# A change to a kernel

A Trainium2 kernel in raw Bass. Each change is traced through the code before it is run; then its result is given, and at the end why.

## The inputs

From the reference program:

~~~python
D_MODEL = 1024
BATCH = 1
SEQ = 256
DEPTH = 2
GRID_W = 64
CTX_LEN = 256
N_MIXERS = 2
EXPAND = 2
D_INNER = EXPAND * D_MODEL
HG_HEAD_DIM = 128
HG_HEADS = D_INNER // HG_HEAD_DIM
HG_CHUNK = 32
N_HG_LAYERS = (DEPTH + 1) // 2
MLA_NOPE_DIM = 128
MLA_ROPE_DIM = 64
MLA_V_DIM = 128
MLA_HEADS = D_INNER // MLA_V_DIM
MLA_Q_RANK = D_MODEL // 4
MLA_KV_RANK = D_MODEL // 8
MLA_SCALE = (MLA_NOPE_DIM + MLA_ROPE_DIM) ** -0.5
N_MLA_LAYERS = DEPTH // 2
ROPE_THETA = 10000.0
ROPE_AXIS_DIM = MLA_ROPE_DIM // 2
Q_BLOCK = 128
NORM_EPS = 1e-6
N_Q_HEADS = 8
N_KV_HEADS = 2
HEAD_DIM = 64
Q_PER_KV = N_Q_HEADS // N_KV_HEADS
ATTN_WIDTH = N_Q_HEADS * HEAD_DIM
KV_WIDTH = N_KV_HEADS * HEAD_DIM
WINDOW = 128
BLOCK = 128
ROPE_BASE = 10000.0
POOL_GROUPS = 4
POOL_GROUP_DIM = 64
POOL_WIDTH = POOL_GROUPS * POOL_GROUP_DIM
POOL_WINDOWS = (2, 4, 8, 16)
FOURIER_GROUPS = 4
FOURIER_GROUP_DIM = 64
FOURIER_WIDTH = FOURIER_GROUPS * FOURIER_GROUP_DIM
N_BRANCHES = 3
D_FF = 2816
def setup_inputs(seed=0):
    out = dict(first_inputs(seed))
    for name, value in second_inputs(seed + 1).items():
        if name != "x":
            out[name + "_2"] = value
    return out
def setup_inputs(seed=0):
    import zlib
    import numpy as np
    out = dict(_drawn_inputs(seed))
    spreads = {}
    factors = {'mla_qa_norm': 2.774,
     'ctx_2': 4.292,
     'norm_mix_2': 8.0,
     'norm_ffn_2': 8.0,
     'attn_sink_2': 8.0,
     'pool_scale_2': 8.0}
    for name, (base, spread) in spreads.items():
        noise = np.random.default_rng([zlib.crc32(name.encode()), seed]).standard_normal(out[name].shape)
        drawn = base * np.exp(spread * noise) if base else spread * noise
        out[name] = __import__('jax').numpy.asarray(drawn.astype(out[name].dtype))
    for name, factor in factors.items():
        out[name] = (out[name] * factor).astype(out[name].dtype)
    return out
~~~

## The kernel

This version passes the check below. Parts that the changes do not touch are left out, as marked.

~~~python
import concourse.bass as bass
from concourse import mybir
from contextlib import ExitStack, contextmanager
import numpy as np
D = 1024
KT = D // 128
CTX = 256
LAT = 256
T = CTX + LAT
NG = T // 128
EPS = 1e-6
HG_HEADS = 16
PAIRS = HG_HEADS // 2
PC = 2 * T
UNITS = PC // 128
LEVELS = 7
MLA_HEADS = 16
# ... lines 18 to 31 left out
def raised(n):
    return n + 1
class Steps:
# ... lines 35 to 41 left out
    def link(self, ins):
        self.mark(ins)
        self.settle()
# ... lines 45 to 60 left out
        self.stages, self.count, self.loads = {}, 0, [0] * len(loaded)
# ... lines 62 to 117 left out
def build(nc, w, const, out):
    F32, I32 = mybir.dt.float32, mybir.dt.int32
    ALU, ACT, AX = mybir.AluOpType, mybir.ActivationFunctionType, mybir.AxisListType.X
    V, S, PE = nc.vector, nc.scalar, nc.tensor
    ctx = ExitStack()
    with ctx:
# ... lines 124 to 127 left out
        ps = ctx.enter_context(nc.psum_tensor("ps", [128, 8, 512], F32))[:, :, :]
        STAT = 7
        def view(ap, *dims, at=0):
            return bass.AP(ap.tensor, ap.offset + at, [list(ap.ap[0])] + [list(d) for d in dims])
# ... lines 132 to 134 left out
        hT = sb("hT", KT * T).rearrange("p (k t) -> p k t", k=KT)
        ring_mem = sb("ring_mem", Ring.WORDS)
        ident = sb("ident", 128)
        ones = sb("ones1024", 128)
        VEC = 520
        vecs = sb("vecs", VEC)
        COND, PRE, POST, MIX, FFN, FINAL, OG, QAG, KVG, PSC, ADAB, MODB, CONV = (
# ... lines 142 to 161 left out
        at = Place()
# ... lines 163 to 165 left out
        at = Place()
        oz = at(HG_HEADS * T).rearrange("p (h t) -> p h t", h=HG_HEADS)
# ... lines 168 to 172 left out
        Qw, Kw, Tw = at(2 * PC), at(2 * PC), at(2 * PC)
# ... lines 174 to 177 left out
        kTw = kT_flat.rearrange("p (d u k) -> p d u k", d=2, u=UNITS)
# ... lines 179 to 183 left out
        o_sq = k_sum.rearrange("p (h t) -> p h t", h=2)
# ... lines 185 to 187 left out
        at = Place()
# ... lines 189 to 206 left out
        at = Place()
        brT = at(8 * T).rearrange("p (k t) -> p k t", k=8)
        yT = at(8 * T).rearrange("p (k t) -> p k t", k=8)
        q_raw = yT[:, 0:4, :]
        k_at = at.at
        kb = at(T)
# ... lines 213 to 229 left out
        amask = at(256).rearrange("p (g t) -> p g t", g=2)
# ... lines 231 to 245 left out
        at = Place()
# ... lines 247 to 252 left out
        at = Place(up_free)
# ... lines 254 to 277 left out
        unpacked, moved, lv_full, lv_free, merged = (
            sem("unpacked"), sem("moved"), sem("lv_full"), sem("lv_free"), sem("merged"))
        kt_full, kt_free, st_full, st_ready, o_full, o_squared, ms_full, rt_ready, o_ready = (
            sem("kt_full"), sem("kt_free"), sem("st_full"), sem("st_ready"), sem("o_full"), sem("o_squared"),
            sem("ms_full"), sem("rt_ready"), sem("o_ready"))
        y_kept, x_added, half_full = sem("y_kept"), sem("x_added"), sem("half_full")
# ... lines 284 to 369 left out
        def whole_tensor(pe, name, n, at=0):
# ... lines 371 to 380 left out
        def norm_vector(dve, st, name, n, at=0):
# ... lines 382 to 385 left out
        def normed_vector(name, src, c0, c1, at=0):
# ... lines 387 to 437 left out
        def modulate_scalar(act, name, shift, halves):
            act.wait_ge(coef_ready, coef_no[name] + 1)
            for k in range(8):
                act.wait_ge(normed, sq_base[name] + k + 1)
                for c in halves:
                    cols = slice(c * 256, c * 256 + 256)
                    S.activation(hT[:, k, cols], hT[:, k, cols], ACT.Identity, scale=coef[:, k, c:c + 1],
                                 bias=shift[:, k, c:c + 1]).then_inc(h_ready, 1)
        def modulate_part_scalar(act, name, part, shift, cols, c):
            act.wait_ge(coef_ready, coef_no[name] + 1)
            for k in range(8):
                act.wait_ge(normed, sq_base[name + part] + k + 1)
                S.activation(hT[:, k, cols], hT[:, k, cols], ACT.Identity, scale=coef[:, k, c:c + 1],
                             bias=shift[:, k, c:c + 1]).then_inc(h_ready, 1)
# ... lines 452 to 463 left out
        eps = sb("eps", 1)
# ... lines 465 to 475 left out
        def strip(name, j, k):
            return ring.slot(name, j).rearrange("p (k n) -> p k n", k=k)
# ... lines 478 to 480 left out
        def _(sp):
# ... lines 482 to 494 left out
            def mod_load(i, h):
                name, l, group = mod_tiles(i, h // 2)
                k0 = h % 2 * 4
# ... lines 498 to 553 left out
            def late_load(n):
                m, q = divmod(n, 4)
                if n == 0:
                    sp.wait_ge(strips_used, ring.stages["up0"]["first"] + FT)
# ... lines 558 to 602 left out
        def ada_group_tensor(pe, t):
            for j in range(4):
                if t == 0:
                    ring.wait_loaded(pe, "ada0", j, 0)
                    wj = strip("ada0", j, 2)
# ... lines 608 to 616 left out
                elif j == 1:
# ... lines 618 to 620 left out
        def hg_mods_tensor(pe, i, idx):
            halves_at, turns_at = mod_steps(i)
            if idx in halves_at:
                h = halves_at.index(idx)
# ... lines 625 to 630 stand in the diff
            elif idx in turns_at:
                s_ = turns_at.index(idx)
                mod_turn_tensor(pe, mod_number(i, s_), mod_bank(i, s_))
        def nth(i, j):
            return i * 4 + (j - 3)
        def hg_parts(j):
            wj = strip("hg_in", j, 8)
            return wj[:, 0:4, 0:128], wj[:, 4:8, 0:128], wj[:, 0:4, 128:256], wj[:, 4:8, 128:256]
        def hg_seven_tensor(pe, i, idx, between=None):
# ... lines 640 to 674 left out
        def hg_project_tensor(pe, i, idx):
# ... lines 676 to 687 left out
            elif idx >= 6:
                pe.wait_ge(dve_freed, idx - 5)
            bank = ps[:, idx % 2, :]
            wj = strip("hg_in", j, 8)
# ... lines 692 to 710 left out
        def wait_projected(eng, i, idx):
            if idx % 2:
                eng.wait_ge(strips_used, ring.stages["hg_in"]["first"] + i * 5 + (idx + 1) // 2)
            else:
                eng.wait_ge(proj_full, i + idx // 2 + 1)
        LV = (3, 4)
# ... lines 717 to 728 stand in the diff
            h = 1 << term >> 1
            w_ = 64
            for b in range(2):
                if term:
                    pe.wait_ge(lv_free, i * 16 + 2 * term + b - 1)
                for u in range(4 * b, 4 * b + 4):
                    for c in range(0, 128, w_):
                        if term == 0:
                            q0, queries = c, q_st[:, u * 128 + c:u * 128 + c + w_]
                        elif h < w_:
                            q0, queries = c, view(Qw, (2 * h, w_ // (2 * h)), (PC + h, 2), (1, h), at=u * 128 + c)
                        else:
                            q0 = c ^ h
                            at_ = u * 128 + q0 + (PC if q0 & h else 0)
                            queries = Qw[:, at_:at_ + w_]
                        keys = (K_c if term else k_sum)[:, u * 128 + c:u * 128 + c + w_]
                        mm = PE.matmul(ps[c:c + w_, LV[b], (u % 4) * 128 + q0:(u % 4) * 128 + q0 + w_], keys, queries, start=True, stop=True)
                mm.then_inc(lv_full, 1)
        def hg_turn_tensor(pe, i):
            pe.wait_ge(merged, i * LEVELS + LEVELS)
            for n in range(4):
                if n >= 2:
                    pe.wait_ge(kt_free, i * 4 + n - 1)
                d, half = divmod(n, 2)
                for u in range(4):
                    c = d * PC + (half * 4 + u) * 128
                    mm = PE.transpose(ps[:, KTB[n % 2], u * 128:u * 128 + 128], Kw[:, c:c + 128], ident)
                mm.then_inc(kt_full, 1)
        def hg_states_tensor(pe, i):
            pe.wait_ge(kt_free, i * 4 + 4)
            pe.wait_ge(moved, i + 1)
            pe.wait_ge(lv_free, i * 16 + 16)
            for s in range(3):
                for hd in range(2):
                    for d in range(2):
                        g = CHAIN[d][s]
                        mm = PE.matmul(ps[:, STB[s], (hd * 2 + d) * 128:(hd * 2 + d) * 128 + 128],
                                       kTw[:, 1 - d, hd * 4 + g, :], v_w[:, g, hd * 128:hd * 128 + 128], start=True, stop=True)
                mm.then_inc(st_full, 1)
        def hg_out_tensor(pe, i):
            pe.wait_ge(st_ready, i + 1)
            for hd in range(2):
                for g in range(4):
# ... lines 772 to 778 left out
                        parts.append((St[:, 0, hd, back, :], Qw[:, u * 128:u * 128 + 128]))
                    for n, (a, b) in enumerate(parts):
                        mm = PE.matmul(dst, a, b, start=n == 0, stop=n == len(parts) - 1)
                mm.then_inc(o_full, 1)
        def hg_mean_tensor(pe, i):
            for hd in range(2):
                pe.wait_ge(o_squared, i * 2 + hd + 1)
                PE.matmul(ps[:, MSB[hd], :], ones, o_sq[:, hd, :], start=True, stop=True).then_inc(ms_full, 1)
        def hg_core_after(pe, i, idx, diagonal=False):
            if idx == 0 and diagonal:
                hg_scores_tensor(pe, i, 0)
            if idx < 7:
                hg_scores_tensor(pe, i, idx + 1)
            if idx == 7:
# ... lines 793 to 795 left out
            if idx == 9:
                hg_out_tensor(pe, i)
                hg_mean_tensor(pe, i)
        def hg_close_tensor(pe, done, ready):
            for j in range(4):
                ring.wait_loaded(pe, "hg_out", j, 0)
                k0 = done if j < 3 else 0
                for k in range(k0, 16):
                    if j == 0:
                        ready(k)
                    mm = PE.matmul(ps[:, j, :], strip("hg_out", j, 16)[:, k, :], oz[:, k, :], start=k == 0, stop=k == 15)
                strip_used(mm)
            for h in range(2):
                lo = CTX - CTX * h
                for j in range(4):
                    ring.wait_loaded(pe, "hg_out", j, 1)
                    if h == 1:
                        pe.wait_ge(y_kept, j + 1)
                    for k in range(16):
                        if h == 1 and j == 3 and k == 4:
                            whole_tensor(pe, "mla_pre_a", LAT, at=CTX)
                        if h == 1 and j == 0 and k == 8:
                            pe.wait_ge(y_kept, 5)
                            quarters_tensor(pe, "hg_post_a", lambda k: y_sq[:, k, CTX:T], LAT)
                        if h == 1 and j == 0 and k == 12:
                            whole_tensor(pe, "hg_post_a", LAT, at=CTX)
                        mm = PE.matmul(ps[:, 4 - 4 * h + j, 0:256], strip("hg_out", j, 16)[:, k, :], oz[:, k, lo:lo + 256],
# ... lines 823 to 827 left out
                    if j == 2:
                        pe.wait_ge(y_kept, 6)
                        quarters_tensor(pe, "mla_pre_a", lambda k: hT[:, k, CTX:T], LAT)
        def mla_close_tensor(pe):
            early = MLA_HEADS - 2
            def product(t, j, k0, k1):
                for k in range(k0, k1):
                    if t == 1 and j == 1 and k == 4:
                        whole_tensor(pe, "mix0_a", CTX)
                    mm = PE.matmul(ps[:, 4 - 4 * t + j, 0:LAT], strip("mla_out", j, 16)[:, k, :], ozm[:, k, :], start=k == 0, stop=k == 15)
# ... lines 838 to 847 left out
            pe.wait_ge(pv_kept, raised(PAIRS - 1))
# ... lines 849 to 852 left out
            pe.wait_ge(pv_kept, raised(PAIRS))
            for j in range(2):
                strip_used(product(0, j, early, 16))
            for t in range(2):
                for j in range(2 - 2 * t, 4):
# ... lines 858 to 861 left out
                    if t == 1 and j == 0:
                        pe.wait_ge(y_kept, 13)
                        quarters_tensor(pe, "mix0_a", lambda k: hT[:, k, 0:CTX], CTX)
        def wait_strip_f(eng, l, f):
            eng.wait_ge(strips_used, ring.stages[f"up{l}"]["first"] + f + 1)
        def wait_strip(eng, name, j, t):
            s = ring.stages[name]
            eng.wait_ge(strips_used, t * s["slots"] + (s["first"] + j + 1))
        def mla_in_tensor(pe):
# ... lines 871 to 880 left out
            pe.wait_ge(y_kept, 11)
# ... lines 882 to 893 left out
            pe.wait_ge(y_kept, 12)
            def read_gates(t):
                for j in range(4):
                    n = 4 * t + j
                    ring.wait_loaded(pe, "mla_z", j, t)
                    if n >= 2:
                        pe.wait_ge(z_kept, raised(n - 1))
# ... lines 901 to 1003 left out
        def mla_mix_tensor(pe, u):
            pe.wait_ge(pt_kept, raised(u + 1))
# ... lines 1006 to 1012 left out
        def mla_turn_tensor(pe, u):
            pe.wait_ge(p_ready, u + 1)
            for hd in range(2):
                if u:
                    pe.wait_ge(*((pt_kept, raised(u)) if hd == 0 else (k_turned, u)))
# ... lines 1018 to 1020 left out
        def mla_values_tensor(pe, p):
# ... lines 1022 to 1025 left out
            pe.wait_ge(pv_kept, raised(p))
# ... lines 1027 to 1046 left out
        def att_banks(u):
            return 2 + 2 * (u % 2)
        def att_out(j):
            return 7 if j % 2 == 0 else 0
        def att_scores_tensor(pe, l, u):
            b = base(l)
            j, g = att_units(l)[u]
            bank = att_banks(u)
            if u >= 2:
                pe.wait_ge(s_exp, b["unit"] + u - 1)
            elif u == 1:
# ... lines 1058 to 1060 left out
            head = lambda h2: slice(h2 * 64, h2 * 64 + 64)
            if g == 0:
                for gc in range(2):
                    for h2 in range(2):
                        mm = PE.matmul(ps[:, bank + h2, gc * CTX:gc * CTX + CTX], q_raw[head(h2), j, gc * 128:gc * 128 + 128],
                                       kb[head(h2), 0:CTX], start=True, stop=True)
            else:
                q0 = CTX * (1 - l) + (g - 2) * 128
                for h2 in range(2):
                    PE.matmul(ps[:, bank + h2, :], q_raw[head(h2), j, q0:q0 + 128], kb[head(h2), :], start=True, stop=False)
                for h2 in range(2):
                    mm = PE.matmul(ps[:, bank + h2, (5 - g) * 128:(5 - g) * 128 + 128], ident, amask[:, g - 2, :],
                                   start=False, stop=True)
            mm.then_inc(s_full, 1)
        def in_tensor(pe, l):
            b = base(l)
            c0 = CTX * l
            n, groups = T - c0, range(2 * l, NG)
            name = f"in{l}"
            ring.wait_loaded(pe, name, 0, 0)
            wj = strip(name, 0, 8)
# ... lines 1082 to 1093 left out
            def queries(j, lo, hi):
                if j % 2 == 0:
                    ring.wait_loaded(pe, name, 1 + j // 2, 0)
                wq = strip(name, 1 + j // 2, 8)
# ... lines 1098 to 1113 left out
            if l == 0:
                pe.wait_ge(y_kept, 20)
# ... lines 1116 to 1144 left out
            PE.matmul(ps[:, 2, 0:LAT], rotb, kb[:, CTX:T], start=True, stop=True).then_inc(rot_full, 1)
            PE.matmul(ps[:, 3, 0:LAT], rotb, q_raw[:, 0, lat], start=True, stop=True).then_inc(rot_full, 1)
# ... lines 1147 to 1166 left out
        def attend_tensor(pe, l, between):
            b = base(l)
            units = att_units(l)
            head = lambda h2: slice(h2 * 64, h2 * 64 + 64)
            def values(u):
# ... lines 1172 to 1176 left out
                nk, nq, q0 = (2, 256, 0) if g == 0 else (4, 128, g * 128)
# ... lines 1178 to 1245 left out
        def merge_tensor(pe, l):
# ... lines 1247 to 1255 left out
            for s in range(MS):
# ... lines 1257 to 1282 left out
                k0, k1 = ((4, 6), (6, 8), (0, 4))[i]
# ... lines 1284 to 1398 left out
        def down_tensor(pe, l):
# ... lines 1400 to 1408 left out
            for j in range(4):
                ring.wait_loaded(pe, name, j, 0)
                wj = strip(name, j, FT)
                for k in range(FT):
                    if j == 0:
                        pe.wait_ge(hid_ready, raised(FT * l + k + 1))
# ... lines 1415 to 1454 left out
        def _(pe):
# ... lines 1456 to 1465 left out
            for n, rows in enumerate(VROWS):
                bank, col = (6, at_) if n < 5 else (4, 0)
                mm = PE.transpose(ps[:, bank, col:col + rows], v_in[n][0:rows, :], ident[0:rows, 0:rows])
                at_ += rows
            mm.then_inc(vec_turned, 1)
            norm_tensor(pe, "hg_pre", lambda k: hT[:, k, :], ones, T)
# ... lines 1472 to 1490 left out
                    hg_mods_tensor(pe, i, idx)
            with pe.Fori(1, PAIRS - 1) as i:
                hg_turn_all(i)
            hg_turn_all(PAIRS - 1)
            pe.wait_ge(act_freed, PAIRS * 6)
            EARLY = HG_HEADS - 2
            early = iter([(j, k) for j in range(2) for k in range(EARLY - 2)] + [(j, k) for j in range(2) for k in (EARLY - 2, EARLY - 1)]
                         + [(2, k) for k in range(EARLY)])
            def early_out(count):
                for _ in range(count):
                    j, k = next(early)
                    if k == 0:
                        ring.wait_loaded(pe, "hg_out", j, 0)
                        if j == 0:
                            pe.wait_ge(o_ready, raised(EARLY - 2))
                    if j == 0 and k == EARLY - 2:
                        pe.wait_ge(o_ready, raised(EARLY))
                    PE.matmul(ps[:, j, :], strip("hg_out", j, 16)[:, k, :], oz[:, k, :], start=k == 0, stop=False)
            early_out(6)
            for idx, count in enumerate((4, 4, 4, 4, 2, 0, 2, 2, 0, EARLY)):
                hg_core_after(pe, PAIRS - 1, idx, True)
                early_out(count)
            def o_heads(k):
                if k >= EARLY:
                    pe.wait_ge(o_ready, raised(k + 1))
            hg_close_tensor(pe, EARLY, o_heads)
# ... lines 1517 to 1528 left out
            norm_tensor(pe, "final_b", lambda k: hT[:, k, 128:256], ones, 128)
            final_tensor(pe, "_b")
        def hg_project_scalar(act, i, idx):
# ... lines 1532 to 1534 left out
            first_turn = isinstance(i, int) and i == 0
            if idx < 4:
# ... lines 1537 to 1541 left out
                S.activation(k_st[:, d, m * T:m * T + T], bank, ACT.Sigmoid, scale=-1.0).then_inc(act_freed, 1)
# ... lines 1543 to 1546 left out
            else:
                S.activation(v_st[:, 2 * m:2 * m + 2, :], bank, ACT.Copy).then_inc(act_freed, 1)
# ... lines 1549 to 1551 left out
        def hg_one_scalar(act, i, j):
            act.wait_ge(one_full, nth(i, j))
            if j == 0:
                act.wait_ge(o_full, raised(i * 2 - 2))
            else:
                act.wait_ge(whole_ready, nth(i, j - 1))
            S.activation(P1_hg, ps[:, 0, 0:256], ACT.Copy).then_inc(one_kept, 1)
        def hg_seven_scalar(act, i, j):
            act.wait_ge(seven_full, nth(i, j))
            S.activation(P57_hg[:, 256:512], ps[:, 1, 256:512], ACT.Copy).then_inc(seven_kept, 1)
        def hg_two_scalar(act, i, j):
# ... lines 1563 to 1568 left out
            S.activation(hg_part(j, 0, 256), ps[:, 0, 0:256], ACT.Copy).then_inc(two_kept, 1)
        def hg_five_scalar(act, i, j):
            act.wait_ge(five_full, nth(i, j))
            S.activation(P57_hg[:, 0:256], ps[:, 1, 0:256], ACT.Copy).then_inc(five_kept, 1)
        def hg_signed_scalar(act, i, j):
            act.wait_ge(whole_ready, nth(i, j))
            if j in (0, 3):
                S.activation(k_st[:, 1 - j // 3, :], hg_whole[j], ACT.Sigmoid, scale=-1.0).then_inc(act_freed, 1)
# ... lines 1577 to 1585 left out
        def hg_keys_scalar(act, i, term):
            if term == 1:
                act.wait_ge(unpacked, i + 1)
            else:
                act.wait_ge(merged, i * LEVELS + term - 1)
            h = 1 << (term - 1)
            S.activation(view(K_c, (2 * h, PC // (2 * h)), (h, 2), (1, h)), comb(Kw, h), ACT.Copy).then_inc(kc_ready, 1)
        def hg_mods_scalar(act, i, idx):
            if idx in mod_steps(i)[1]:
                s_ = mod_steps(i)[1].index(idx)
                mod_keep_scalar(act, mod_number(i, s_), mod_bank(i, s_), mod_used, mod_halves(i) + (2 * s_ + 2))
        def hg_turn_scalar(act, i):
            for n in range(4):
                act.wait_ge(kt_full, i * 4 + n + 1)
                d, half = divmod(n, 2)
                S.activation(kTw[:, d, half * 4:half * 4 + 4, :], ps[:, KTB[n % 2], :], ACT.Copy).then_inc(kt_free, 1)
        def hg_square_scalar(act, i):
            for hd in range(2):
                act.wait_ge(o_full, raised(i * 2 + hd + 1))
                S.activation(o_sq[:, hd, :], ps[:, OB[hd], :], ACT.Square).then_inc(o_squared, 1)
        def hg_mean_scalar(act, i):
            for hd in range(2):
                act.wait_ge(ms_full, i * 2 + hd + 1)
                S.activation(hg_root[hd], ps[:, MSB[hd], :], ACT.Sqrt, bias=eps, scale=8.0).then_inc(rt_ready, 1)
        hg_root = (root, rstd)
        def post_scalar(act, name, first, sq, lo):
            def src(k):
                act.wait_ge(y_kept, first[k])
                return hT[:, k, lo:lo + 256]
            norm_scalar(act, name, src, lambda k: sq[:, k, :], 256, at=lo)
        def hg_close_scalar(act):
            for j in range(4):
                wait_strip(act, "hg_out", j, 0)
                S.activation(hT[:, j, :], ps[:, j, :], ACT.Copy).then_inc(y_kept, 1)
            for h in range(2):
                lo = CTX - CTX * h
                cols = slice(lo, lo + 256)
                part = "_ab"[0] + "ab"[h]
                for j in range(4):
                    if h == 0:
                        act.wait_ge(half_full, j + 1)
                    else:
                        wait_strip(act, "hg_out", j, 1)
                    S.activation(hT[:, 4 + j, cols], ps[:, 4 - 4 * h + j, 0:256], ACT.Copy).then_inc(y_kept, 1)
# ... lines 1630 to 1635 left out
        def mla_close_scalar(act):
            def keep(t):
                for j in range(4):
                    wait_strip(act, "mla_out", j, t)
                    S.activation(hT[:, 4 * t + j, CTX:T], ps[:, 4 - 4 * t + j, 0:LAT], ACT.Copy).then_inc(y_kept, 1)
# ... lines 1641 to 1653 left out
        def mla_scalar(act):
            def read_gates(n0, n1):
                for n in range(n0, n1):
# ... lines 1657 to 1659 left out
                    else:
                        wait_strip(act, "mla_z", j, t)
                        act.wait_ge(z_kept, raised(n - 1))
# ... lines 1663 to 1671 left out
            S.activation(root[:, 0:LAT], stat("qa", LAT), ACT.Sqrt, bias=eps, scale=8.0 / 2).then_inc(root_ready, 1)
            act.wait_ge(stat_summed, norm_no["kva"] + 1)
            S.activation(krot, stat("kva", T), ACT.Sqrt, bias=eps, scale=8.0).then_inc(root_ready, 1)
            read_gates(4, 8)
            def nope_keep(p):
                act.wait_ge(qn_full, p + 1)
                if p == 0:
                    act.wait_ge(z_kept, raised(8))
                if p >= 2:
                    act.wait_ge(qk_full, p - 1)
                S.activation(qn[:, p % 2, :, :], ps[:, p % 2, :].rearrange("p (h t) -> p h t", h=2), ACT.Copy).then_inc(qn_kept, 1)
            def rope_keep(r):
                act.wait_ge(rope_full, r + 1)
                S.activation(qpe[:, 2 * r:2 * r + 2, :], ps[:, 4 + r % 2 * 2, :].rearrange("p (i t) -> p i t", i=2),
                             ACT.Copy).then_inc(rope_kept, 1)
            nope_keep(0)
            act.wait_ge(kvt_full, 1)
            S.activation(kvT, ps[:, 6, :].rearrange("p (g r) -> p g r", g=NG), ACT.Copy).then_inc(kvt_kept, 1)
# ... lines 1690 to 1693 left out
            def exps(u):
# ... lines 1695 to 1697 left out
                for hd in range(2):
                    ins = S.activation(Pm[:, u % 2, hd, :], ps[:, u % 2 * 2 + hd, :], ACT.Exp, scale=MLA_SCALE,
                                       bias=stm[:, u % 2, 1, hd:hd + 1], accum_out=stm[:, u % 2, 2, hd:hd + 1])
# ... lines 1701 to 1733 left out
        def attend_scalar(act, l):
            b = base(l)
            units = att_units(l)
            def exps(u):
# ... lines 1738 to 1742 left out
                for c in range(n):
                    h2, k0 = c * nk // T, c * nk % T
                    S.activation(sc[:, u % 2, h2, k0:k0 + nk], ps[:, att_banks(u) + h2, k0:k0 + nk], ACT.Exp, scale=ATT_SCALE,
                                 bias=stb[:, u % 2, 1, c:c + 1], accum_out=stb[:, u % 2, 3, c:c + 1])
# ... lines 1747 to 1751 left out
            for u, (j, g) in enumerate(units):
# ... lines 1753 to 1757 left out
                S.activation(PTb[:, 0, :], ps[:, 6, :], ACT.Copy).then_inc(pt_kept, 1)
                if u % 2 == 0:
                    act.wait_ge(pt_full, b["ptf"] + 2 * u + 2)
                    S.activation(PTb[:, 1, :], ps[:, 1, :], ACT.Copy).then_inc(k_turned, 1)
# ... lines 1762 to 1764 left out
        def branches_scalar(act, l):
            b = base(l)
            ns = 2 - l
            def four(ct):
# ... lines 1769 to 1771 left out
                S.activation(view(brT, (256, ns), (128, 2), at=(6 + ct) * T + l * 256), view(bank, (CS, ns), (128, 2)),
                             ACT.Copy).then_inc(odd_kept, 1)
            four(0)
            for gp in range(2):
                act.wait_ge(br_full, b["br"] + 6 + gp)
                S.activation(brT[:, 4 + gp, l * 256:T], ps[:, (3, 6)[gp], l * 256:T], ACT.Identity,
                             scale=vecs[:, PSC + 2 * l + gp:PSC + 2 * l + gp + 1]).then_inc(br_act_kept, 1)
            four(1)
        def merge_scalar(act, l):
            n = T - CTX * l
            hw = n // 2
            for s in range(MS):
                t, i = divmod(s, 3)
                wait_strip(act, f"merge{l}", i, t)
                S.activation(P1_mg[:, 0:hw], mg_region(l, s, "P1", hw), ACT.Copy).then_inc(mg_one_kept, 1)
# ... lines 1787 to 1791 left out
        def up_scalar(act, l):
# ... lines 1793 to 1796 left out
            for f in range(FT):
                act.wait_ge(strips_used, ring.stages[f"up{l}"]["first"] + f + 1)
                S.activation(P1_up[:, 0:n // 2], up_region(f, "P1", n // 2), ACT.Copy).then_inc(p1_kept, 1)
                act.wait_ge(c_ready, FT * l + f + 1)
                if f >= 2:
                    act.wait_ge(hid_ready, raised(FT * l + f - 1))
                for part in range(2):
                    S.activation(acc[:, f % 2 * 2 + part, 0:n], C_up[f % 2][:, part, 0:n], ACT.Identity,
                                 scale=tap(l, 1, f, part)).then_inc(tap_ready, 1)
# ... lines 1806 to 1809 left out
        def _(act):
# ... lines 1811 to 1814 left out
            def first_rows():
                mod_keep_scalar(act, 0, ps[:, 4, :], strips_used, ring.stages["ada0"]["first"] + 4)
# ... lines 1817 to 1831 left out
            def hg_turn_all(i, more=True):
                for idx in range(10):
                    j = idx // 2
                    if idx >= 8:
                        hg_project_scalar(act, i, idx)
                    elif idx % 2:
                        hg_five_scalar(act, i, j)
# ... lines 1839 to 1845 stand in the diff
                        if j:
                            hg_signed_scalar(act, i, j - 1)
                        hg_two_scalar(act, i, j)
                    if idx == 7:
                        act.wait_ge(dve_freed, i * 4 + 2)
                        hg_turn_scalar(act, i - 1)
                        hg_signed_scalar(act, i, 3)
                hg_square_scalar(act, i - 1)
# ... lines 1854 to 1866 stand in the diff
            hg_mean_scalar(act, PAIRS - 1)
            hg_close_scalar(act)
            mla_scalar(act)
# ... lines 1870 to 1875 left out
            for l in range(2):
                c0 = CTX * l
                if l == 1:
                    for c, part in enumerate(("_a", "_b")):
# ... lines 1880 to 1897 left out
            for g, (part, lo, hi) in enumerate(halves(1)):
                norm_scalar(act, "final" + part, x_ready(1, "down", part, slice(CTX + lo, CTX + hi)), lambda k: hT[:, k, lo:hi], 128, at=lo)
                for k in range(8):
                    act.wait_ge(normed, sq_base["final" + part] + k + 1)
                    S.activation(hT[:, k, lo:hi], hT[:, k, lo:hi], ACT.Identity, scale=vecs[:, FINAL + k:FINAL + k + 1]).then_inc(h_ready, 1)
                act.wait_ge(o_turned, 2 * g + 2)
                S.activation(o_out[:, g, 512:1024], ps[:, (6, 2)[g] + 1, :], ACT.Copy).then_inc(out_copied, 1)
        def hg_unpack_vector(dve, st, i):
            first = isinstance(i, int) and i == 0
# ... lines 1907 to 1911 left out
            if not first:
                dve.wait_ge(o_full, raised(i * 2))
            dve.wait_ge(dve_freed, i * 4 + 4)
            V.tensor_tensor(view(Qw, (PC, 2), (1, PC)), view(q_st, (0, 2), (1, PC)), f_st, ALU.mult)
            if not first:
                dve.wait_ge(ms_full, i * 2)
            V.tensor_tensor(k_sum, k_st[:, 0, :], k_st[:, 1, :], ALU.add).then_inc(unpacked, 1)
        def hg_scores_vector(dve, st, i, term):
            src = [ps[:, LV[b], :].rearrange("p (u t) -> p u t", u=4) for b in range(2)]
            dst = [A_w[:, 4 * b:4 * b + 4, :] for b in range(2)]
            if term == 0:
                for b in range(2):
                    dve.wait_ge(lv_full, i * 16 + b + 1)
                    V.tensor_copy(dst[b], src[b]).then_inc(lv_free, 1)
# ... lines 1926 to 1930 left out
            dve.wait_ge(kc_ready, i * LEVELS + term)
            V.tensor_tensor(comb(Kw, h), comb(Kw, h), view(Tw, (2 * h, n), (-PC - h, 2), (0, h), at=PC + h), ALU.mult)
            dve.wait_ge(lv_full, i * 16 + 2 * term + 2)
            V.tensor_tensor(comb(Qw, h), comb(Qw, h), view(Tw, (2 * h, n), (PC - h, 2), (0, h), at=h), ALU.mult).then_inc(merged, 1)
            for b in range(2):
                mask = view(masks_i, (0, 4), (1, 128), at=(term - 1) * 128)
                V.copy_predicated(dst[b], mask, src[b]).then_inc(lv_free, 1)
            dve.wait_ge(merged, i * LEVELS + term)
            st.link(V.tensor_tensor(view(Tw, (PC, 2), (2 * h, n)), view(Tw, (PC, 2), (2 * h, n)),
                                    view(Tw, (PC, 2), (2 * h, n), at=h), ALU.mult))
        def hg_states_vector(dve, st, i):
            for s in range(3):
                dve.wait_ge(st_full, i * 3 + s + 1)
                for hd in range(2):
                    for d in range(2):
# ... lines 1946 to 1949 left out
                        else:
                            tot = Tw[:, d * PC + (hd * 4 + CHAIN[d][s]) * 128:][:, 0:1]
                            ins = V.scalar_tensor_tensor(dst, St[:, d, hd, s - 1, :], tot, src, ALU.mult, ALU.add)
# ... lines 1953 to 2005 left out
        def hg_root_vector(dve, i, hd):
            dve.wait_ge(rt_ready, raised(i * 2 + hd + 1))
            V.reciprocal(hg_root[hd], hg_root[hd])
        def hg_read_vector(dve, st, i):
            for hd in range(2):
                zs = view(oz, (1, T), at=(i * 2 + hd) * T)
                st.link(V.tensor_tensor(zs, ps[:, OB[hd], :], zs, ALU.mult))
                V.scalar_tensor_tensor(zs, zs, vecs[:, OG:OG + 1], hg_root[hd], ALU.mult, ALU.mult).then_inc(o_ready, 1)
# ... lines 2014 to 2025 left out
        def hg_mods_vector(dve, i, s_):
            name, l, group = mod_tiles(i, s_)
            dst, bias = mod_target(name, l)
# ... lines 2029 to 2102 left out
        def in_vector(dve, st, l):
# ... lines 2104 to 2117 left out
            rope_vector(st, kb[:, CTX:T], kb[:, CTX:T], ps[:, 2, 0:LAT], cosb, sinb, k_rot).then_inc(qj_ready, 1)
            lat = slice(CTX * (1 - l), CTX * (1 - l) + LAT)
            dve.wait_ge(rot_full, b["rot"] + 2)
            rope_vector(st, q_raw[:, 0, lat], q_raw[:, 0, lat], ps[:, 3, 0:LAT], cosb, sinb, fcs[:, 0, 0:LAT]).then_inc(qj_ready, 1)
            dve.wait_ge(rot_full, b["rot"] + 3)
            three = lambda ap: view(ap, (0, 3), (1, LAT))
            rope_vector(st, q_raw[:, 1:4, lat], q_raw[:, 1:4, lat], view(ps[:, 4, :], (LAT, 3), (1, LAT)), three(cosb), three(sinb),
# ... lines 2125 to 2134 left out
        def att_top_vector(dve, st, l, u):
            b = base(l)
            j, g = att_units(l)[u]
            nh = 2 if g == 0 else 1
            n, nk = 2 * nh, T // nh
            heads = lambda ap: view(ap, (4, 2), (0, nh), at=l * 8 + j)
            part = lambda k: view(stb, (nh, 2), (1, nh), at=(u % 2) * 20 + k * 4)
            dve.wait_ge(s_full, b["unit"] + u + 1)
            st.link(V.reduce_max(stb[:, u % 2, 0, 0:n], view(ps[:, att_banks(u), :], (nk, n), (1, nk)), AX))
            st.link(V.scalar_tensor_tensor(part(1), part(0), -ATT_SCALE, heads(nsink), ALU.mult, ALU.min))
            V.tensor_tensor(part(2), part(1), heads(sink), ALU.add).then_inc(s_max, 1)
        def attend_vector(dve, st, l):
            b = base(l)
            units = att_units(l)
            for u, (j, g) in enumerate(units):
                n, nk = (4, 256) if g == 0 else (2, 512)
                dve.wait_ge(s_exp, b["unit"] + u + 1)
                st.link(V.tensor_tensor(stb[:, u % 2, 3, 0:n], stb[:, u % 2, 3, 0:n], stb[:, u % 2, 2, 0:n], ALU.add))
                st.link(V.reciprocal(stb[:, u % 2, 4, 0:n], stb[:, u % 2, 3, 0:n]))
# ... lines 2154 to 2185 left out
        def merge_vector(dve, st, l):
            n, c0 = T - CTX * l, CTX * l
            hw = n // 2
            def gather(s):
# ... lines 2190 to 2194 left out
                if s >= 2:
                    dve.wait_ge(mg_read, raised(MS * l + s - 1))
# ... lines 2197 to 2205 left out
                V.tensor_tensor(C[:, 0, hw:n], U(2), P("P3"), ALU.add).then_inc(mg_gathered, 1)
            def blend(s):
                t, i = divmod(s, 3)
                dve.wait_ge(gates_ready, raised(MS * l + s + 1))
# ... lines 2210 to 2222 left out
                dve.wait_ge(mg_read, raised(MS * l + s + 1))
# ... lines 2224 to 2226 left out
                for m in range(2):
                    V.tensor_tensor(dst[:, m], dst[:, m], Y_mg[:, m, 0:n], ALU.add).then_inc(y_ready, 1)
# ... lines 2229 to 2262 left out
        def up_vector(dve, st, l):
# ... lines 2264 to 2282 left out
            def conv(f):
                dve.wait_ge(tap_ready, 2 * (FT * l + f + 1))
                dve.wait_ge(c_ready, FT * l + f + 1)
                for k, (d0, s0) in ((0, (1, 0)), (2, (0, 1))):
                    for part in range(2):
                        dst = view(acc, (256, ns), (1, 255), at=(f % 2 * 2 + part) * T + d0)
                        src = C_up[f % 2][:, part, 0:n].rearrange("p (s t) -> p s t", s=ns)[:, :, s0:s0 + 255]
                        ins = V.scalar_tensor_tensor(dst, src, tap(l, k, f, part), dst, ALU.mult, ALU.add)
# ... lines 2291 to 2364 left out
        def _(dve):
# ... lines 2366 to 2371 left out
            for n, raised_sem in enumerate((rt_ready, o_ready, z_kept, pt_kept, pv_kept, gates_ready, mg_read, y_ready, hid_ready, o_full)):
# ... lines 2373 to 2401 left out
            hg_unpack_vector(dve, st, 0)
            hg_sums_vector(dve, st, 1, 0)
            def core(i, gates, first=False, more=True):
                hg_scores_vector(dve, st, i, 0)
                for term in range(1, 8):
                    hg_scores_vector(dve, st, i, term)
                    if not gates and term == 2:
                        for hd in range(2):
                            hg_root_vector(dve, i - 1, hd)
                    if gates and term % 2:
                        hg_gather_vector(dve, st, i + 1, term // 2)
                    if not gates and term == 4:
                        hg_read_vector(dve, st, i - 1)
                    if gates and term == 4:
                        hg_mods_vector(dve, i + 1, 0)
                        for m in range(2):
                            hg_read_gate_vector(dve, i + 1, m)
                    if gates and term == 6:
                        for m in range(2):
                            hg_query_gate_vector(dve, i + 1, m)
                if gates and not more:
                    hg_mods_vector(dve, i + 1, 1)
                if gates and not first:
                    for hd in range(2):
                        hg_root_vector(dve, i - 1, hd)
                    hg_read_vector(dve, st, i - 1)
                hg_states_vector(dve, st, i)
                if gates:
                    if more:
# ... lines 2431 to 2433 left out
            with st.loop(2, PAIRS - 1, LEVELS + 16) as i:
# ... lines 2435 to 2437 left out
            for hd in range(2):
                hg_root_vector(dve, PAIRS - 1, hd)
            hg_read_vector(dve, st, PAIRS - 1)
# ... lines 2441 to 2445 left out
            for c, part in enumerate(("_a", "_b")):
# ... lines 2447 to 2497 left out
        def move_pool(pool, i):
# ... lines 2499 to 2502 left out
            if not (isinstance(i, int) and i == 0):
                pool.wait_ge(o_full, raised(i * 2))
# ... lines 2505 to 2507 left out
        def _(pool):
            pool.dma_start(ident, const["ident"]).then_inc(tab_loaded, 16)
# ... lines 2510 to 2637 left out
~~~

## The check

Each version is built for the chip and then run in the instruction-level simulator with its race detector on. The run must end, and the outputs must be finite and agree with the reference within bounds. A version can fail by a data race, a semaphore race, a deadlock, NaN or inf, wrong values, a read of memory that it has not written, or a refusal by the build. The simulator fills memory that was never written with NaN and refuses most reads of bytes that still belong to an earlier tile. The race detector takes semaphore waits and drains, with what follows from them, as order. Queue order serves between TensorE's matmuls and transposes, except in the row-tile case below; on another engine it does not order a compute instruction's write after an earlier compute instruction's read, whatever the distance. It also counts as data races, when nothing orders them, two engines on one PSUM bank and 32-partition quadrant, reads included; two matmuls from different row tiles of one tiling mode into one bank and quadrant; and two Pool instructions in which different Q7 cores both read or both write the same 16 partitions, the cores being counted from each operand's start partition. A wait on an engine's compute instruction covers its earlier compute instructions. Most reads of SBUF or PSUM bytes last written under another tensor's name are refused, padding included.

## Change 1, to the kernel above

~~~diff
--- before.py
+++ after.py
@@ -625,6 +625,7 @@
                 name, l, group = mod_tiles(i, h // 2)
                 if h == 0 and not (isinstance(i, int) and i == 0):
                     pe.wait_ge(mod_ready, mod_number(i, 0))
+                    pe.wait_ge(rt_ready, raised(i * 2 - 2))
                 pe.wait_ge(mod_loaded, mod_halves(i) * 16 + (h * 16 + 16))
                 mm = mod_half_tensor(pe, mod_bank(i, h // 2), 0 if name == "ada_w" else 1, h % 2, mod_mem)
                 mm.then_inc(mod_used, 1)
@@ -717,12 +718,12 @@
         KTB = (2, 5)
         STB = (3, 4, 2)
         OB = (6, 7)
-        MSB = (5, 3)
+        MSB = (5, 2)
         CHAIN = ((1, 0, 3), (0, 1, 2))
         def hg_scores_tensor(pe, i, term):
             if term == 0:
                 pe.wait_ge(unpacked, i + 1)
-                if not (isinstance(i, int) and i == 0):
+                if isinstance(i, int) and i == PAIRS - 1:
                     pe.wait_ge(rt_ready, raised(i * 2))
             else:
                 pe.wait_ge(kc_ready, i * LEVELS + term)
@@ -1839,7 +1840,7 @@
                     elif idx:
                         hg_one_scalar(act, i, j)
                         hg_seven_scalar(act, i, j)
-                    if idx < LEVELS:
+                    if 0 < idx < LEVELS:
                         hg_keys_scalar(act, i - 1, idx + 1)
                     hg_mods_scalar(act, i, idx)
                     if idx < 8 and idx % 2 == 0:
@@ -1854,13 +1855,15 @@
                 if more:
                     hg_one_scalar(act, i + 1, 0)
                     hg_seven_scalar(act, i + 1, 0)
+                hg_keys_scalar(act, i, 1)
                 hg_mean_scalar(act, i - 1)
             hg_one_scalar(act, 1, 0)
             hg_seven_scalar(act, 1, 0)
+            hg_keys_scalar(act, 0, 1)
             with act.Fori(1, PAIRS - 1) as i:
                 hg_turn_all(i)
             hg_turn_all(PAIRS - 1, False)
-            for term in range(1, LEVELS + 1):
+            for term in range(2, LEVELS + 1):
                 hg_keys_scalar(act, PAIRS - 1, term)
             hg_turn_scalar(act, PAIRS - 1)
             hg_square_scalar(act, PAIRS - 1)
~~~

### Trace

1. The hunks in order.
- `hg_mods_tensor`: at `h == 0` of a non-first turn, a new PE wait `rt_ready >= raised(i * 2 - 2)`.
- `MSB`: the second mean-square bank moves from 3 to 2.
- `hg_scores_tensor`, term 0: the `rt_ready >= raised(i * 2)` wait stays only for the int `PAIRS - 1`.
- ACT turn body: keys no longer issued at idx 0.
- ACT: `hg_keys_scalar(act, i, 1)` moves to the end of each turn, before `hg_mean_scalar(act, i - 1)`. One copy goes before the loop, and the tail runs terms 2 to 7.

2. Are the keys still complete and in order? Before the loop comes (pair 0, term 1). Turn i=1, idx 1 to 6 gives pair 0, terms 2 to 7, and its end gives (1,1). Turn 7 gives pair 6, terms 2 to 7, then (7,1), and the tail gives terms 2 to 7 of pair 7. `kc_ready` is therefore raised 7 times per pair in the old sequence, and the waits `i * LEVELS + term` still match.

3. Does putting keys(i,1) before mean(i-1) deadlock? Keys wait for `unpacked >= i + 1`. The printed waits of `hg_unpack_vector` for pair i are `o_full`, `dve_freed` and `ms_full >= 2i`. `ms_full` needs `o_squared`, which `hg_square_scalar(act, i - 1)` raises earlier on ACT. The `hg_root_vector` printed ahead of it in `core` is for pair i-2, whose mean ended a turn earlier. No cycle shows; lines 1907 to 1911 are left out.

4. Is overwriting K_c early safe? PE reads K_c for pair i-1 in scores up to term 7, issued at idx 6. The transposes follow at idx 7 and raise `kt_full`, and `hg_turn_scalar(act, i - 1)` waits for that on ACT before keys(i,1). The write is ordered.

5. Is bank 3 safe without the score wait? Its remaining users in the core are LV[0] and STB[0]. DVE reads the states before unpacking the next pair, and term 0 waits for `unpacked`, so the removed wait no longer guards a mean in bank 3.

6. Counts of the new wait: at i=1 it asks for 1, met by the initial raise; at i=4 it asks for 7, the raise plus means 0 to 2; at i=7 it asks for 13, through pair 5. Those are the means issued in the previous turn, so transposes into banks 2 and 5 at idx 7 come after ACT's reads, provided `halves_at` puts `h == 0` earlier. `mod_steps` and `mod_bank` are left out.

7. Bank 2 inside one pair: KTB[0], then STB[2], then the mean. Does the mean overwrite unread states? The mean waits for `o_squared`, which follows `o_full`, which follows `st_ready`, raised by DVE from the states. That order closes for every pair.

8. Who else uses bank 2 in the last pair? `early_out` writes `ps[:, j, :]` with j from 0 to 2. The iterator holds 2*12 = 24 items, then 4 more for j 0 and 1, then 14 items with j=2. Calls before the last total 6+4+4+4+4+2+0+2+2+0 = 28, exactly the j 0 and 1 items. The final count, `EARLY` = 14, follows `hg_core_after(pe, PAIRS - 1, 9, True)`, and is entirely j=2, bank 2.

9. At idx 9 that call runs `hg_out_tensor` and `hg_mean_tensor`. The latter's second matmul writes `ps[:, MSB[1], :]`, now bank 2, and raises `ms_full` to 16. ACT then runs `S.activation(hg_root[hd], ps[:, MSB[hd], :], ACT.Sqrt, ...)`, reading bank 2. Next on PE is `PE.matmul(ps[:, 2, :], ..., start=k == 0)`.

10. Is anything between that ACT read and the PE write? For j=2, k=0 the only wait is `ring.wait_loaded(pe, "hg_out", j, 0)`, a weight load. Both `o_ready` waits are under `j == 0`. The `rt_ready >= raised(14)` wait covers pair 6 and was passed at term 0, while this read raises `rt_ready` to 17. PE queue order covers the two matmuls but not ACT's read. The Trainium skill's PSUM page says a TensorE write against a ScalarE access in one bank and quadrant is a collision, not arbitrated.

11. With bank 3 the first later writer was the j=3 product in `hg_close_tensor`, after `o_heads` waits for `o_ready` at k=14 and 15 with j=0; that order followed the square root. Bank 2 gets its writer before those waits.

12. The unordered Sqrt read and j=2 matmul in bank 2 exist on every run. Destroyed mean squares could also spoil values, but the detector meets the race first. The forecast is a data race at the last pair.

Verdict before the run: it fails with a data race (chance of passing: 4 in 100).

### Result

The version failed with a data race.

~~~text
PsumBankConflict: PSUM bank conflict (core 0): Activation READ(ps) and the earlier PE WRITE(ps) both use PSUM bank 2, partitions 0-31, and nothing orders them: the earlier instruction is PE instruction #3020 and engine Activation is only synchronized with PE instructions through #3010.
Prior Instruction I-2305 :  PE Matmult out=[dt.float32@ps_set+1024:[[4096, 128], [1, 512]]] in=[dt.float32@arena_set+4608:[[29100, 128], [1, 512]], dt.float32@ring_mem_set+5248:[[12288, 128], [1, 128]]] start_tensor_calc=False stop_tensor_calc=False tile_size=(128, 128) tile_position=(0, 0) 
Current Instruction I-8411 : ACT Activation wait:S[ms_full]>=16 out=[dt.float32@rstd_set:[[512, 128], [1, 512]]] in=[dt.float32@ps_set+1024:[[4096, 128], [1, 512]], dt.float32@eps_set:[[1, 128], [1, 1]], 8, 0] func=ActivationFunctionType.Sqrt  update:S[rt_ready]++1
~~~

## Trying a fix

Step 10 found this: I-8411 is the `hg_root[1]` Sqrt on bank 2, and #3020 is a j=2 `early_out` product beyond #3010. A repair can make PE await the last pair's second `rt_ready` raise before j=2, k=0, the first such writer; `MSB` can stay.

~~~diff
--- before.py
+++ after.py
@@ -1505,4 +1505,6 @@
                         if j == 0:
                             pe.wait_ge(o_ready, raised(EARLY - 2))
+                        if j == 2:
+                            pe.wait_ge(rt_ready, raised(PAIRS * 2))
                     if j == 0 and k == EARLY - 2:
                         pe.wait_ge(o_ready, raised(EARLY))
~~~

The wait asks for 17: the initial raise plus two per pair over eight pairs. It is met once the Sqrt of bank 2 ends, and that Sqrt needs only `ms_full` 16, raised by a matmul already issued, so no cycle arises. All bank 2 products follow it on PE. The remaining risk is a second fault in the left-out `mod_steps` and `mod_bank`, whose use of banks 2 and 5 rests on the new `h == 0` wait. Chance of passing: 88 in 100.

The patched version passed the check.

The pass confirms that the patched version orders the bank 2 products of j=2 after ACT's second `Sqrt`. It was not run on a chip. The added wait, for 17 on `rt_ready`, cures the fault and keeps the change whole. It gives up the overlap of the j=2 early products with that `Sqrt`. The forecast guessed at the left-out `mod_steps` and `mod_bank`. The pass does not prove the hunk that adds the `h == 0` wait, as no run tested it alone.

## Why change 1 failed

The deciding rule comes from the check: two engines on one PSUM bank and quadrant need an order between them, and PE's queue order says nothing of a read by ACT. Before the change the second mean of each pair sat in bank 3, whose next writer in the last pair, the j=3 product, followed the `o_ready` waits in `o_heads`, and those follow the square root. On a chip an overlap would raise `PSUM_COLLISION` and can return wrong data, and the `start` write could also replace unread mean squares.

The trace in hindsight. Steps 8 to 10 decided it, and they hold. The message shows a later matmul than the k=0 one named in step 10, in the same batch; the wait placed ahead of k=0 orders both. Step 3's closing rests partly on left-out unpack lines, step 5's claim that DVE reads the states before unpacking on left-out lines of `core`, and step 6's on `mod_steps` and `mod_bank`. The patched version passed with those parts of the change in place, which agrees with the three steps but tests none of them alone.

To carry over. When a PSUM result moves to another bank, list every later writer of that bank in the peeled last iteration too, and find the wait that puts each one after the other engine's read. PE queue order between the matmuls does not cover that read.
